# A change to a kernel

A Trainium2 kernel in Tile for eight cores. Each change is traced through the code before it is run; then its result is given, and at the end why.

## The inputs

From the reference program:

~~~python
D_MODEL = 1024
BATCH = 1
SEQ = 512
DEPTH = 2
N_GROUPS = 4
GROUP_WIDTH = D_MODEL // N_GROUPS
D_MIX = N_GROUPS * GROUP_WIDTH
HEAD_DIM = 64
N_HEADS_G = GROUP_WIDTH // HEAD_DIM
RWKV_LORA = 32
RWKV_DECAY_SCALE = math.exp(-0.5)
RWKV_LNX_EPS = 64e-5
RWKV_IN = 3 * GROUP_WIDTH + 2 * RWKV_LORA
RWKV_COLS = RWKV_IN + GROUP_WIDTH
BRANCH_COLS = 4 * GROUP_WIDTH
W_IN_COLS = RWKV_COLS + 3 * BRANCH_COLS
CONV_WIDTH = 3
MOBA_BLOCK = 256
MOBA_TOPK = 3
MOBA_QBLOCK = 128
RET_CHUNK = 128
REL_BUCKETS = 32
REL_MAX_DIST = 128
NORM_EPS = 1e-6
kernel_name = "hymba_style_rwkv7_conv_moba_retnet_hybrid"
_drawn_inputs = setup_float32
def setup_float32(seed: int = 0) -> dict:
    key = jax.random.key(0)
    ks = jax.random.split(key, 17)
    f32 = jnp.float32
    nrm = lambda k, shape: jax.random.normal(k, shape, f32)
    G, L = GROUP_WIDTH, RWKV_LORA
    return {
        "x": nrm(ks[0], (BATCH, SEQ, D_MODEL)),
        "norm_w": 1.0 + 0.02 * nrm(ks[1], (DEPTH, D_MODEL)),
        "w_in": nrm(ks[2], (DEPTH, D_MODEL, W_IN_COLS)) * D_MODEL ** -0.5,
        "w_out": nrm(ks[3], (DEPTH, D_MIX, D_MODEL)) * D_MIX ** -0.5,
        "rwkv_mu": jax.random.uniform(ks[4], (DEPTH, RWKV_IN), f32),
        "rwkv_w0": 0.5 * nrm(ks[5], (DEPTH, G)),
        "rwkv_w2": nrm(ks[6], (DEPTH, L, G)) * 0.5 * L ** -0.5,
        "rwkv_a0": 0.5 * nrm(ks[7], (DEPTH, G)),
        "rwkv_a2": nrm(ks[8], (DEPTH, L, G)) * 0.5 * L ** -0.5,
        "rwkv_k_k": 0.85 + 0.05 * nrm(ks[9], (DEPTH, G)),
        "rwkv_k_a": 1.0 + 0.05 * nrm(ks[10], (DEPTH, G)),
        "rwkv_r_k": 0.1 * nrm(ks[11], (DEPTH, N_HEADS_G, HEAD_DIM)),
        "rwkv_lnx_w": 1.0 + 0.02 * nrm(ks[12], (DEPTH, G)),
        "rwkv_lnx_b": 0.02 * nrm(ks[13], (DEPTH, G)),
        "conv_w": nrm(ks[14], (DEPTH, CONV_WIDTH, G)) * CONV_WIDTH ** -0.5,
        "rel_bias": 0.5 * nrm(ks[15], (REL_BUCKETS, N_HEADS_G)),
        "final_norm_w": 1.0 + 0.02 * nrm(ks[16], (D_MODEL,)),
    }
def setup_float32(seed=0):
    import zlib
    import numpy as np
    out = dict(_drawn_inputs(seed))
    spreads = {}
    factors = {'rwkv_k_k': 8.0,
     'rwkv_lnx_w': 6.953,
     'rwkv_lnx_b': 6.882,
     'final_norm_w': 8.165,
     'rel_bias': 3.522}
    for name, (base, spread) in spreads.items():
        noise = np.random.default_rng([zlib.crc32(name.encode()), seed]).standard_normal(out[name].shape)
        drawn = base * np.exp(spread * noise) if base else spread * noise
        out[name] = __import__('jax').numpy.asarray(drawn.astype(out[name].dtype))
    for name, factor in factors.items():
        out[name] = (out[name] * factor).astype(out[name].dtype)
    return out
def setup_inputs():
    return {k: jnp.asarray(v).astype(jnp.bfloat16) for k, v in setup_float32(0).items()}
~~~

## The kernel

This version passes the check below. Parts that the changes do not touch are left out, as marked.

~~~python
import math
import ml_dtypes
import numpy as np
import concourse.bass as bass
from concourse import mybir
bf = mybir.dt.bfloat16
f32 = mybir.dt.float32
ACT = mybir.ActivationFunctionType
OP = mybir.AluOpType
GROUPS = [list(range(8))]
T, D, L = 512, 1024, 2
C = 64
DECAY = math.exp(-0.5)
NEG = -1.0e30
NP_ = 14
(MU_R, MU_K, MU_V, MU_L, W0, A0, K_K, K_A, R_K, LNW, LNB, CW0, CW1, CW2) = range(NP_)
def input_shard_spec():
    hd = ("core_b", "hbm")
    return {
        "x": (None, ("core_a", "core_b", "hbm"), None),
        "rwkv_w0": (None, hd),
        "rwkv_w2": (None, None, hd),
# ... lines 23 to 32 left out
def _bucket(d):
    d = np.asarray(d)
    df = np.maximum(d, 1).astype(np.float32)
    large = 16 + (np.log(df / np.float32(16)) / np.float32(math.log(8.0)) * np.float32(16)).astype(np.int32)
    large = np.minimum(large, 31)
    return np.where(d < 16, d, large)
def _pack(parts, rows=128):
    offs, arrs, o = {}, [], 0
    for k, v in parts.items():
        offs[k] = (o, v.shape[1])
        arrs.append(v)
        o += v.shape[1]
    return offs, np.concatenate(arrs, 1).astype(ml_dtypes.bfloat16)
def _consts():
# ... lines 47 to 53 left out
    rw = {
# ... lines 55 to 58 left out
        "scanm": np.tile((np.arange(256) % 64 != 0).astype(np.float32), (128, 1)),
# ... lines 60 to 64 left out
    th = (1.0 / (10000.0 ** np.linspace(0.0, 1.0, 32, dtype=np.float32))).astype(np.float32)
# ... lines 66 to 68 left out
    at = {
        "flip": eye[::-1].copy(),
        "swp": swp,
        "cos": np.concatenate([np.ones((64, T)), cs], 0),
        "sin": np.concatenate([np.zeros((64, T)), sn], 0),
    }
# ... lines 75 to 82 left out
def _decay_tables():
    out = np.zeros((4, 128, T), np.float32)
    s = np.arange(128)[:, None]
    t = np.arange(T)[None, :]
    for h in range(4):
        lg = math.log(1.0 - 2.0 ** (-5.0 - h))
        out[h] = np.where(t >= s, np.exp(lg * np.maximum(t - s, 0)), 0.0)
    return out.reshape(512, T).astype(ml_dtypes.bfloat16)
def kernel(tc, ins, outs):
    nc = tc.nc
    V, S, G, PE = nc.vector, nc.scalar, nc.gpsimd, nc.tensor
    pid = nc.partition_id()
    (co, carr), (ro, rarr), (ao, aarr), oarr = _consts()
    NT = max(rarr.shape[1], aarr.shape[1])
# ... lines 97 to 110 left out
    SYNC = mybir.DependencyInfo(mybir.DependencyClass.Sync, mybir.DependencyReason.DATA)
    with contextlib.ExitStack() as es:
        pool = es.enter_context(tc.sbuf_pool(name="glob", bufs=1))
        dpool = es.enter_context(tc.tile_pool(name="dr", bufs=1, space=bass.MemoryType.DRAM))
        def sb(shape, dt, name):
            return pool.tile(shape, dt, name=name)
# ... lines 117 to 128 left out
        def load_nw(l, eng):
            src = ins["norm_w"][l] if l < 2 else ins["final_norm_w"]
            src = src[0:D]
            src = bass.AP(tensor=src.tensor, offset=src.offset, ap=[[512, 2], [0, 64], [1, 512]])
            return [eng.dma_start(out=nws[l][:], in_=src)]
# ... lines 134 to 136 left out
        K = {k: cst[:, o:o + n] for k, (o, n) in co.items()}
# ... lines 138 to 140 left out
        held = []
        def load_w(l, slots, eng, hold=False):
            wv = ins["w_in"][l].rearrange("(k p) c -> p k c", p=128)
            for q in slots:
                rwo = (0, None, 256, 1088, 512, 1344, 832, 1600, 1856)[q]
                ato = (2112, 3136, 2368, 3392, 2624, 3648, 2880, 3904, 2112)[q]
                if q == 1:
                    base = isat * (ato - 768) + isat * h64 + 768
                else:
                    base = h64 + isat * (ato - rwo) + rwo
                i = eng.dma_start(out=wts[l][:, :, q, :], in_=wv[:, :, bass.ds(base, 64)])
                if hold:
                    held.append(i)
        def load_wo(l):
            wov = ins["w_out"][l].rearrange("(a e c p) n -> e a p c n", a=2, e=2, c=4, p=64)
            for e in range(2):
                for a in range(2):
                    held.append(nc.sync.dma_start(out=wos[l][64 * e:64 * e + 64, 4 * a:4 * a + 4, :], in_=wov[e, a]))
# ... lines 159 to 173 left out
        def late_params():
            for p, v in ((LNW, "rwkv_lnx_w"), (LNB, "rwkv_lnx_b")):
                held.append(nc.gpsimd.dma_start(out=prow[:, p, :], in_=ins[v][:, :]))
            held.append(nc.gpsimd.dma_start(out=prow[:, R_K, :], in_=ins["rwkv_r_k"][:, 0, :]))
            held.append(nc.gpsimd.dma_start(out=prow[:, CW0:CW0 + 3, :], in_=ins["conv_w"][:, :, :]))
            held.append(V.tensor_copy(lw[64:128, :, :], lw[0:64, :, :]))
        dect = sb([128, 512], bf, "dect")
        bv = sb([1, 640], bf, "bv")
        bdram = dpool.tile([1, 640], bf, name="bdram")
# ... lines 183 to 187 left out
        cdg = [sb([128, 3, 128], bf, f"cdg{l}") for l in range(L)]
# ... lines 189 to 191 left out
        NOSYNC = mybir.DependencyInfo(mybir.DependencyClass.NoSync, mybir.DependencyReason.DATA)
        def prm_cols(psum, lo, hi):
            pps = psum([128, hi - lo, 2], bf)
            for i in range(lo, hi):
                for th in range(2):
                    PE.transpose(pps[64 * th:64 * th + 64, i - lo, :], prow[:, i, :], K["eye"][0:2, 0:2])
            V.tensor_copy(prm[:, lo:hi, :], pps[:])
        def params(psum):
            prm_cols(psum, 0, A0 + 1)
            V.tensor_scalar(omu[:], prm[:, 0:4, :], -1.0, 1.0, OP.mult, OP.add)
            V.tensor_scalar(hwa[:], prm[:, W0:A0 + 1, :], 0.5, None, OP.mult)
        def params2(psum):
            prm_cols(psum, A0 + 1, NP_)
            V.tensor_scalar(hka[:, 0, :], prm[:, K_A, :], 0.5, None, OP.mult)
            V.tensor_scalar(hka[:, 1, :], prm[:, K_A, :], -0.5, 1.0, OP.mult, OP.add)
        def warm(psum, n, rhs=None, after=None):
            if rhs is None:
                rhs = last_pl[0][:].rearrange("p b t -> p (b t)")
            wps_ = psum([128, math.prod(rhs.shape[1:])])
            for i in range(n):
                for d in range(2):
                    m = PE.matmul(wps_[64 * d:64 * d + 64, :], lhsT=K["eye"][:, 64 * d:64 * d + 64], rhs=rhs, start=True, stop=True)
                    if after is not None and i + d == 0:
                        tc.add_manual_dep(m.ins, after.ins.name, NOSYNC, reason="filler behind this")
        last_pl = [None]
        def bias_table(psum):
            for i, (a, b) in enumerate(((0, 512), (512, 640))):
                bps = psum([1, 512])
                PE.matmul(bps[:, 0:b - a], lhsT=rb[:], rhs=oneh[:, a:b], start=True, stop=True)
                S.copy(bv[:, a:b], bps[:, 0:b - a])
            nc.gpsimd.dma_start(out=bdram[:], in_=bv[:])
            bsrc = bdram[0:1, 0:512]
            bsrc = bass.AP(tensor=bsrc.tensor, offset=bsrc.offset, ap=[[1, 128], [1, 512]])
            return nc.gpsimd.dma_start(out=btab[:], in_=bsrc)
        hTs = [[sb([128, 8, 4, 64], bf, f"hT{l}{d}") for d in range(2)] for l in range(L)]
        ymine = sb([128, 512], bf, "ymine")
        yalls = [sb([128, 8, 64], bf, f"yall{l}") for l in range(L)]
        fin = [sb([128, 8, 256], bf, f"fin{d}") for d in range(2)]
# ... lines 230 to 234 left out
        QRI = sb([128, 4, 3, 64], bf, "QRI")
        ysq = sb([128, 4, 65], f32, "ysq")
        HPZ = sb([128, 4, 2, 64], f32, "HPZ")
# ... lines 238 to 241 left out
        def init_consts():
            V.memset(ysq[:, :, 64:65], 64e-5)
            V.memset(Pt[:, :, 0:1], 1.0)
            V.memset(halo[0:64, :], 0.0)
            V.memset(rsb[0:64, :], 1.0)
            V.memset(qsc[0:64, 0:1], 0.125)
            V.memset(qsc[64:128, 0:1], 1.0)
            V.memset(qsc[0:64, 1:2], 1.0)
            V.memset(qsc[64:128, 1:2], 0.125)
        def rstd(xh, name, psb, split=False):
            ss = [pool.tile([128, 1], f32, name=f"ss{name}{h}") for h in range(2)]
            nps = psb.tile([128, 1], f32, name="nps", tag="p0")
            for h in range(2):
                junk = pool.tile([128, 256], bf, name=f"junk{h}", tag=f"junk{h}")
                if split and h == 1:
                    V.scalar_tensor_tensor(junk[:], xh[h], 1.0, xh[h], OP.mult, OP.mult, accum_out=ss[h][:])
                else:
                    S.activation(junk[:], xh[h], ACT.Square, accum_out=ss[h][:])
                m = PE.matmul(nps[:], lhsT=pairt[:], rhs=ss[h][:], start=h == 0, stop=h == 1)
            warm(lambda sh: psb.tile(sh, f32, name='wm', tag='p2'), 5, K["eye"].unsqueeze(1).broadcast_to([128, 2, 128]), m)
            rst = pool.tile([128, 1], f32, name=f"rst{name}")
            ms = pool.tile([128, 1], f32, name=f"ms{name}")
            mi = V.tensor_scalar(ms[:], nps[:], 1e-6, None, OP.add)
            pw = G.tensor_tensor(rst[:], ms[:], mhalf[:, 0:1], OP.pow)
            return rst, mi, pw
        def boundary(xh, nw, name, psb, cc, sems, hT, split=False):
            xnw = [pool.tile([128, 256], bf, name=f"xnw{h}", tag=f"xnw{h}") for h in range(2)]
# ... lines 269 to 274 left out
            if not split:
                tc.add_manual_dep(x1.ins, mi.ins.name, NOSYNC, reason="the mean square goes first")
            rdg = pool.tile([128, 128], bf, name="rdg", tag="rdg")
            V.tensor_scalar(rdg[:], K["eye"], rst[:], None, OP.mult)
            tps = psb.tile([128, 4, 2, 64], f32, name="tps", tag="p1b")
# ... lines 280 to 282 left out
            for d in range(2):
                pl = pool.tile([128, 4, 64], bf, name=f"pl{d}{name}")
                c = (S.copy if d == 0 else V.tensor_copy)(pl[:], tps[:, :, d, :])
                pls.append((pl, c))
            for d in range(2):
                cc.remote_dma_broadcast_einops(
# ... lines 289 to 293 left out
            if not split:
                warm(lambda sh: psb.tile(sh, f32, name="wm", tag="p2"), 12, xs[:, 0:256], m2)
            return pls[1][1], pls[0][1], m2, pw
        def rwkv(l, open_exchange):
            hT = hTs[l]
            wt = wts[l]
            def hx(k, th):
                return hT[k // 4][:, 4 * th:4 * th + 4, k % 4, :]
            def P(i):
                return prm[:, i, l:l + 1]
            with contextlib.ExitStack() as e2:
                wp = e2.enter_context(tc.sbuf_pool(name=f"rw{l}", bufs=1))
                pp = e2.enter_context(tc.psum_pool(name=f"rp{l}", bufs=1))
                def w(name, shape=(128, 256), dt=bf):
                    return wp.tile(list(shape), dt, name=f"{name}_{l}")
                cnt = [0, 0]
                def ps(shape, dt=f32):
                    cnt[0] += 1
                    return pp.tile(shape, dt, name=f"ps{cnt[0]}_{l}", tag=f"b{cnt[0] % ring[0]}")
                ring = [6]
                def side(shape, dt=f32):
                    cnt[1] += 1
                    return pp.tile(shape, dt, name=f"sd{cnt[1]}_{l}", tag=f"s{cnt[1] % 2}")
                TH = (slice(0, 64), slice(64, 128))
                def proj(wfn, half, p):
                    for k in range(4 * half, 4 * half + 4):
                        for th in range(2):
                            PE.matmul(p[TH[th]], lhsT=wfn(k), rhs=hx(k, th), start=k == 0, stop=k == 7)
                def side_piece(q, k0, k1, p):
                    for k in range(k0, k1):
                        for th in range(2):
                            PE.matmul(p[TH[th]], lhsT=wt[:, k, q, :], rhs=hx(k, th), start=k == 0, stop=k == 7)
                def side_half(q, half, p):
                    proj(lambda k: wt[:, k, q, :], half, p)
                def mix(p, mi, out, eng=V):
                    t1 = wp.tile([128, 256], f32, name=f"mx{mi}_{l}")
                    S.activation(t1[:], p[:], ACT.Copy, scale=omu[:, mi, l:l + 1])
                    V.scalar_tensor_tensor(out[:, 1:256], p[:, 0:255], P(mi), t1[:, 1:256], OP.mult, OP.add)
                    V.tensor_copy(halo[64:128, mi:mi + 1], p[0:64, 255:256])
                    eng.tensor_scalar(out[:, 0:1], halo[:, mi:mi + 1], P(mi), t1[:, 0:1], OP.mult, OP.add)
                def v3(t):
                    return t[:].rearrange("p (c t) -> p c t", c=4)
                def dmm(out, lh, rh, start=True, stop=True, cs_=range(4)):
                    for c in cs_:
                        for th in range(2):
                            PE.matmul(out(TH[th], c), lhsT=lh(TH[th], c), rhs=rh(TH[th], c), start=start, stop=stop)
                mask4 = K["mask"].rearrange("p (a t) -> p a t", a=2).unsqueeze(1).broadcast_to([128, 4, 2, 64])
                maskl4 = K["maskl"].unsqueeze(1).broadcast_to([128, 4, 64])
                eye4 = K["eye64"].unsqueeze(1).broadcast_to([128, 4, 64])
                ey = K["eye"]
                if l == 0:
                    G.tensor_copy(QRI[:, :, 2, :], eye4)
                    G.memset(HPZ[:], 0.0)
                warm(ps, 13 if l == 0 else 12)
                man = tc.manual_schedule(engines={mybir.EngineType.PE, mybir.EngineType.Activation, mybir.EngineType.DVE, mybir.EngineType.Pool})
                man.__enter__()
                pk, lo, pr, pv = [ps([128, 256]) for _ in range(4)]
                for q, p in ((2, pk), (1, lo), (0, pr)):
                    side_half(q, 0, p)
                for q, p in ((2, pk), (1, lo), (0, pr)):
                    side_half(q, 1, p)
                side_half(4, 0, pv)
                if l == 0:
                    params(side)
                    params2(side)
                    warm(side, 4)
                lm, km, rm, vm = w("lm"), w("km"), w("rm"), w("vm")
                mix(pk, MU_K, km)
                mix(lo, MU_L, lm)
                pbc = side([128, 2, 256])
                pgh = side([128, 2, 256])
                pb, pc, pg, ph = pbc[:, 0], pbc[:, 1], pgh[:, 0], pgh[:, 1]
                side_half(3, 0, pb)
                sq = w("sq")
                S.activation(sq[:], km[:], ACT.Square, scale=P(K_K))
                nps = ps([128, 4])
                for c in range(4):
                    for th in range(2):
                        PE.matmul(nps[TH[th], c:c + 1], lhsT=sq[TH[th], 64 * c:64 * c + 64], rhs=K["blk"][TH[th], 64 * th:64 * th + 1], start=True, stop=True)
                ssb = w("ssb", (128, 4), f32)
                V.tensor_scalar(ssb[:], nps[:], 1e-24, None, OP.max)
                rin = w("rin", (128, 4))
                G.tensor_tensor(rin[:], ssb[:], mhalf[:], OP.pow)
                lt = w("lt")
                i = S.activation(lt[:], lm[:], ACT.Tanh)
                if l == 0:
                    late_loads(i)
# ... lines 381 to 383 left out
                for th in range(2):
                    PE.matmul(wps[TH[th], :], lhsT=lw[64 * th:64 * th + 32, l, :], rhs=lt[64 * th:64 * th + 32, :], start=True, stop=True,
                              tile_position=(64 * th, 64 * th))
                for th in range(2):
                    PE.matmul(aps[TH[th], :], lhsT=lw[64 * th + 32:64 * th + 64, l, :], rhs=lm[64 * th + 32:64 * th + 64, :], start=True, stop=True,
                              tile_position=(64 * th + 32, 64 * th))
                side_half(4, 1, pv)
                side_half(3, 1, pb)
                tw = w("tw", dt=f32)
                S.activation(tw[:], wps[:], ACT.Tanh, bias=hwa[:, 0, l:l + 1], scale=0.5)
                ta = w("ta")
                S.activation(ta[:], aps[:], ACT.Tanh, bias=hwa[:, 1, l:l + 1], scale=0.5)
                ff = w("ff")
                S.activation(ff[:], ta[:], ACT.Identity, bias=hka[:, 1, l:l + 1], scale=hka[:, 0, l:l + 1])
                sg = w("sg", dt=f32)
                V.tensor_scalar(sg[:], tw[:], 1.0, None, OP.add)
                cs = w("cs", dt=f32)
                V.tensor_tensor_scan(cs[:], K["scanm"], sg[:], 0.0, OP.mult, OP.add)
                cs3 = cs[:].rearrange("p (c t) -> p c t", c=4)
                rinv = ps([128, 256])
                for c in range(4):
                    for th in range(2):
                        PE.matmul(rinv[TH[th], 64 * c:64 * c + 64], lhsT=rin[TH[th], c:c + 1].broadcast_to([64, 64]), rhs=ey[TH[th], 64 * th:64 * th + 64], start=True, stop=True)
                kp = w("kp")
                G.tensor_tensor(kp[:], km[:], ff[:], OP.mult)
                pinv = w("pinv", (128, 4, 64), f32)
                S.activation(pinv[:], cs3, ACT.Exp, scale=0.5 * DECAY)
                S.activation(Pt[:, :, 1:65], cs3, ACT.Exp, scale=-0.5 * DECAY)
                side_half(5, 0, pc)
                side_half(5, 1, pc)
                side_half(6, 0, pg)
                side_half(6, 1, pg)
                kkn = w("kkn")
                V.scalar_tensor_tensor(kkn[:], km[:], P(K_K), rinv[:], OP.mult, OP.mult)
                abk = w("abk")
                V.scalar_tensor_tensor(abk[:], ta[:], 1.0, kkn[:], OP.add, OP.mult)
                nB = w("nB", (128, 4, 64))
                V.scalar_tensor_tensor(nB[:], v3(abk), -0.5, pinv[:], OP.mult, OP.mult)
                V.tensor_tensor(QRI[:, :, 0, :], v3(kkn), Pt[:, :, 0:64], OP.mult)
                Kt = w("Kt", (128, 4, 64))
                G.tensor_tensor(Kt[:], v3(kp), pinv[:], OP.mult)
                G.tensor_tensor(QRI[:, :, 1, :], v3(rm), Pt[:, :, 1:65], OP.mult)
                v1, v2 = w("v1", dt=f32), w("v2", (128, 257), f32)
                G.memset(v2[0:64, 0:1], 0.0)
                S.activation(v2[:, 1:257], pv[:], ACT.Copy, scale=P(MU_V))
                S.activation(v1[:], pv[:], ACT.Copy, scale=omu[:, MU_V, l:l + 1])
                G.tensor_copy(v2[64:128, 0:1], v2[0:64, 256:257])
                G.tensor_tensor(vm[:], v1[:], v2[:, 0:256], OP.add)
                pbs, tcg, pcs, c3 = w("pbs"), w("tcg"), w("pcs"), w("c3")
                tg = w("tg")
                cc_ = w("cc", (128, 258))
                cu = w("cu", (128, 258))
                n1p, ntp = ps([128, 4, 64]), ps([128, 4, 64])
                dmm(lambda s, c: n1p[s, c], lambda s, c: QRI[s, c, 0, :], lambda s, c: nB[s, c])
                dmm(lambda s, c: ntp[s, c], lambda s, c: nB[s, c], lambda s, c: QRI[s, c, 0, :])
                N1, NT = w("N1", (128, 4, 64)), w("NT", (128, 4, 64))
                V.tensor_tensor(N1[:], n1p[:], maskl4, OP.mult)
                V.tensor_tensor(NT[:], ntp[:], mask4[:, :, 0, :], OP.mult)
                S.copy(pbs[:], pb)
                S.copy(cc_[:, 2:258], pc)
                side_half(7, 0, ph)
                Ktok = w("Ktok", (128, 4, 64))
                MB = w("MB", (128, 4, 2, 64))
                def tok_major(dst, src):
                    t_ = ps([128, 4, 64], bf)
                    for c in range(4):
                        for th in range(2):
                            PE.transpose(t_[TH[th], c, :], src[TH[th], c, :], ey[TH[th], 64 * th:64 * th + 64])
                    S.copy(dst, t_[:])
                def arb():
                    ab_ = ps([128, 4, 64])
                    dmm(lambda s, c: ab_[s, c], lambda s, c: nB[s, c], lambda s, c: QRI[s, c, 1, :])
                    V.tensor_tensor(MB[:, :, 0, :], ab_[:], mask4[:, :, 1, :], OP.mult)
                X0 = w("X0", (128, 4, 2, 64))
                xprev = [X0[:, 0:2]]
                xa = lambda s, c: X0[s, c]
                def square(lev, Pn, PT_):
                    q1 = ps([128, 4, 64])
                    dmm(lambda s, c: q1[s, c], lambda s, c: Pn[s, c, :], lambda s, c: PT_[s, c, :])
                    P1 = w(f"P1{lev}", (128, 4, 64))
                    V.tensor_copy(P1[:], q1[:])
                    P0 = None
                    if lev < 4:
                        q0 = ps([128, 4, 64])
                        dmm(lambda s, c: q0[s, c], lambda s, c: PT_[s, c, :], lambda s, c: Pn[s, c, :])
                        P0 = w(f"P0{lev}", (128, 4, 64))
                        S.copy(P0[:], q0[:])
                    return P0, P1
                def apply(lev, xacc, PT_):
                    xpa, xpb = ps([128, 2, 2, 64]), ps([128, 2, 2, 64])
                    na, nb = w(f"Xa{lev}", (128, 2, 2, 64)), w(f"Xb{lev}", (128, 2, 2, 64))
                    for c in range(4):
                        for th in range(2):
                            s = TH[th]
                            o = (xpa, xpb)[c // 2][s, c % 2]
                            PE.matmul(o, lhsT=PT_[s, c, :], rhs=xacc(s, c), start=True, stop=c < 2)
                            if c >= 2:
                                PE.matmul(o, lhsT=ey[s, 64 * th:64 * th + 64], rhs=xacc(s, c), start=False, stop=True)
                    V.tensor_tensor(na[:], xpa[:], xprev[0], OP.add)
                    S.copy(nb[:], xpb[:])
                    xprev[0] = na[:]
                    return lambda s, c: (na, nb)[c // 2][s, c % 2]
                Pn, PT_ = N1, NT
                Pq = square(0, Pn, PT_)
                MK = w("MK", (128, 4, 2, 64))
                kps = ps([128, 4, 2, 64])
                dmm(lambda s, c: kps[s, c], lambda s, c: Kt[s, c], lambda s, c: QRI[s, c, 0:2, :])
                V.tensor_tensor(MK[:, :, 0, :], kps[:, :, 0, :], mask4[:, :, 0, :], OP.mult)
                tq = ps([128, 4, 64], bf)
                for c in range(4):
                    for th in range(2):
                        PE.transpose(tq[TH[th], c, :], QRI[TH[th], c, 0, :], ey[TH[th], 64 * th:64 * th + 64])
                S.copy(X0[:, :, 0, :], tq[:])
                Vt = w("Vt", (128, 4, 64))
                tv = ps([128, 4, 64])
                vm3 = v3(vm)
                for c in range(4):
                    for th in range(2):
                        PE.matmul(tv[TH[th], c, :], lhsT=vm3[TH[th], c, :], rhs=K["vcen"][TH[th], :], start=True, stop=True)
                S.copy(Vt[:], tv[:])
                Pq1 = square(1, *Pq)
                av = ps([128, 4, 64])
                dmm(lambda s, c: av[s, c], lambda s, c: MK[s, c, 0, :], lambda s, c: Vt[s, c, :])
                S.copy(X0[:, :, 1, :], av[:])
                side_piece(7, 4, 8, ph)
                rk, gs = w("rk"), w("gs")
                gl, bg, bon = w("gl"), w("bg"), w("bon")
                G.tensor_tensor(rk[:], rm[:], kp[:], OP.mult)
                V.tensor_tensor(MK[:, :, 1, :], kps[:, :, 1, :], mask4[:, :, 1, :], OP.mult)
                for lev in range(5):
                    nxt = Pq1 if lev == 0 else square(lev + 1, *Pq) if lev < 4 else None
                    xa = apply(lev, xa, PT_)
                    PT_ = Pq[1]
                    Pq = nxt
                    if lev == 0:
                        tok_major(Ktok[:], Kt)
                        G.tensor_scalar(rblk[l][:], K["blk"], P(R_K), None, OP.mult)
                        for j in range(3):
                            G.tensor_scalar(cdg[l][:, j, :], K["eye"], P(CW0 + j), None, OP.mult)
                    if lev == 1:
                        tok_major(MB[:, :, 1, :], nB)
                        arb()
                    if lev == 2:
                        S.activation(tg[:], pg, ACT.Tanh, scale=0.5)
                        V.tensor_tensor(cu[:, 2:258], ph, cc_[:, 2:258], OP.mult)
                        G.memset(cu[0:64, 0:2], 0.0)
                        G.tensor_copy(cu[64:128, 0:2], cu[0:64, 256:258])
                    if lev == 3:
                        V.scalar_tensor_tensor(gs[:], tg[:], 1.0, pg, OP.add, OP.mult)
                        G.tensor_scalar(gl[:], gs[:], P(LNW), 0.5, OP.mult, OP.mult)
                    if lev == 4 and l == 0:
                        open_exchange()
                    if lev == 1:
                        pcg_ = side([128, 2, 256])
                        pcg, bo = pcg_[:, 0], pcg_[:, 1]
                    if lev >= 1:
                        side_piece(8, 2 * lev - 2, 2 * lev, pcg)
                    if lev == 4:
                        S.activation(tcg[:], pcg, ACT.Tanh, scale=0.5)
                        V.scalar_tensor_tensor(pcs[:], tcg[:], 1.0, pcg, OP.add, OP.mult)
                xa = apply(5, xa, PT_)
                def ZW(s, c, a):
                    return xa(s, c)[:, a, :]
                gfa, gfb = ps([128, 2, 2, 64]), ps([128, 2, 2, 64])
                FGa = w("FGa", (128, 2, 2, 64))
                FGb = w("FGb", (128, 2, 2, 64))
                SG = w("SG", (128, 4, 2, 64))
                def gfmm(c):
                    for th in range(2):
                        s = TH[th]
                        o = (gfa, gfb)[c // 2][s, c % 2]
                        PE.matmul(o, lhsT=ZW(s, c, 0), rhs=MB[s, c, :, :], start=True, stop=c < 2)
                        if c >= 2:
                            PE.matmul(o, lhsT=ey[s, 64 * th:64 * th + 64], rhs=QRI[s, c, 1:3, :], start=False, stop=True)
                gfmm(0)
                gfmm(1)
                hp = ps([128, 4, 64])
                for c in range(4):
                    for th in range(2):
                        s = TH[th]
                        PE.matmul(hp[s, c], lhsT=Ktok[s, c, :], rhs=Vt[s, c, :], start=True, stop=False)
                        PE.matmul(hp[s, c], lhsT=MB[s, c, 1, :], rhs=ZW(s, c, 1), start=False, stop=True)
                gfmm(2)
                gfmm(3)
                V.tensor_tensor(FGa[:], gfa[:], QRI[:, 0:2, 1:3, :], OP.add)
                V.tensor_tensor(HPZ[:, :, 0, :], hp[:], Pt[:, :, 64:65].broadcast_to([128, 4, 64]), OP.mult)
                S.copy(FGb[:], gfb[:])
                def FG(s, c, a):
                    return (FGa, FGb)[c // 2][s, c % 2, a, :]
                g0 = ps([128, 64])
                for th in range(2):
                    PE.matmul(g0[TH[th], :], lhsT=FG(TH[th], 0, 1), rhs=ey[TH[th], 64 * th:64 * th + 64], start=True, stop=True)
                S.activation(SG[:, 1, 1, :], g0[:], ACT.Copy, scale=Pt[:, 0, 64:65])
                V.tensor_copy(SG[:, 1, 0, :], HPZ[:, 0, 0, :])
                PE.matmul(bo, lhsT=rblk[l][:], rhs=rk[:], start=True, stop=True)
                cvp = side([128, 256])
                for j in range(3):
                    PE.matmul(cvp[:], lhsT=cdg[l][:, j, :], rhs=cu[:, j:j + 256], start=j == 0, stop=j == 2)
                yT = pp.tile([128, 4, 64], f32, name=f"yT_{l}", tag="b4")
                yp = pp.tile([128, 4, 64], f32, name=f"yp_{l}", tag="b5")
                ring[0] = 4
                def yterm(n, th, c):
                    s = TH[th]
                    first = c == 0 and n == 0
                    last = n == (1 if th == 0 and c == 0 else 2)
                    a, b = ((lambda: (MK[s, c, 1, :], Vt[s, c, :])), (lambda: (MB[s, c, 0, :], ZW(s, c, 1))), (lambda: (FG(s, c, 0), Sx(th, c))))[n]()
                    PE.matmul(yp[s, c], lhsT=a, rhs=b, start=first, stop=last, skip_group_check=True)
                    PE.matmul(yT[s, c], lhsT=b, rhs=a, start=first, stop=last, skip_group_check=True)
                H1 = TH[1]
                S1 = w("S1", (128, 4, 64))
                def Sx(th, c):
                    return SG[TH[0], c, 0, :] if th == 0 else S1[TH[1], c, :]
                for j in (1, 2):
                    sp = ps([128, 2, 64])
                    for th in range(2):
                        PE.matmul(sp[TH[th]], lhsT=FG(TH[th], j, 1), rhs=SG[TH[th], j], start=True, stop=True)
                    V.scalar_tensor_tensor(SG[:, j + 1], sp[:], Pt[:, j, 64:65], HPZ[:, j], OP.mult, OP.add)
                    if j == 1:
                        V.scalar_tensor_tensor(c3[:], cvp[:], 0.5, pbs[:], OP.mult, OP.mult)
                    if j == 2:
                        V.tensor_tensor(bon[:], bo, vm[:], OP.mult)
                        G.tensor_scalar(bon[:], bon[:], P(LNB), 0.5, OP.add, OP.mult)
                        G.tensor_tensor(bg[:], bon[:], gs[:], OP.mult)
                    if j == 1:
                        for th in range(2):
                            G.tensor_tensor(ymine[64:128, 256 * th:256 * th + 256], c3[TH[th], :], pcs[TH[th], :], OP.mult)
                    for c in range(4):
                        for th in range(2):
                            yterm(j - 1, th, c)
                    warm(ps, 2, Vt[:].rearrange("p c t -> p (c t)"))
                sp = ps([128, 64])
                PE.matmul(sp[0:64], lhsT=FG(TH[0], 3, 1), rhs=SG[TH[0], 3, 0, :], start=True, stop=True)
                V.scalar_tensor_tensor(S1[64:128, 0, :], sp[0:64, :], Pt[0:64, 3, 64:65], HPZ[0:64, 3, 0, :], OP.mult, OP.add)
                gt = ps([128, 3, 64], bf)
                for j in range(3):
                    PE.transpose(gt[H1, j, :], SG[H1, j + 1, 1, :], ey[H1, 64:128])
                GT = w("GT", (128, 3, 64))
                S.copy(GT[H1], gt[H1])
                for c in range(1, 4):
                    yterm(2, 0, c)
                warm(ps, 2, Vt[:].rearrange("p c t -> p (c t)"))
                sa = ps([128, 3, 64])
                for j in range(3):
                    PE.matmul(sa[H1, j, :], lhsT=GT[H1, j, :], rhs=S1[H1, 0, :], start=True, stop=True)
                V.tensor_tensor(S1[H1, 1:4, :], sa[H1], SG[H1, 1:4, 0, :], OP.add)
                warm(ps, 2, SG[:, 2:4].rearrange("p c a t -> p (c a t)"))
                for c in range(4):
                    yterm(2, 1, c)
                S.activation(ysq[:, :, 0:64], yp[:], ACT.Square, scale=0.125)
                st = w("st", (128, 4), f32)
                V.tensor_reduce(st[:], ysq[:], mybir.AxisListType.X, OP.add)
                yr = w("yr", (128, 4))
                G.tensor_tensor(yr[:], st[:], mhalf[:], OP.pow)
                warm(ps, 8, SG[:, 2:4].rearrange("p c a t -> p (c a t)"))
                yg = w("yg", dt=f32)
                V.tensor_tensor(yg[:], yT[:].rearrange("p c t -> p (c t)"), gl[:], OP.mult)
                rbp = ps([128, 256])
                for c in range(4):
                    for th in range(2):
                        PE.matmul(rbp[TH[th], 64 * c:64 * c + 64], lhsT=yr[TH[th], c:c + 1].broadcast_to([64, 64]), rhs=ey[TH[th], 64 * th:64 * th + 64], start=True, stop=True)
                y1 = w("y1")
                V.tensor_tensor(y1[:], yg[:], rbp[:], OP.mult)
                for th in range(2):
                    V.tensor_tensor(ymine[0:64, 256 * th:256 * th + 256], y1[TH[th], :], bg[TH[th], :], OP.add)
                warm(ps, 10, yr[:].unsqueeze(2).broadcast_to([128, 4, 64]))
                man.__exit__(None, None, None)
        def attn(l, open_exchange):
            hT = hTs[l]
            wt = wts[l]
            with contextlib.ExitStack() as e2:
                wp = e2.enter_context(tc.sbuf_pool(name=f"at{l}", bufs=1))
                pp = e2.enter_context(tc.psum_pool(name=f"ap{l}", bufs=1))
                def w(name, shape=(128, 512), dt=bf):
                    return wp.tile(list(shape), dt, name=f"{name}_{l}")
                cnt = [0]
                ring = [0]
                def ps(shape, dt=f32):
                    cnt[0] += 1
                    return pp.tile(shape, dt, name=f"as{cnt[0]}_{l}", tag=f"b{cnt[0] % 7}")
                U = slice(64, 128)
                man = tc.manual_schedule(engines={mybir.EngineType.PE, mybir.EngineType.Activation, mybir.EngineType.DVE, mybir.EngineType.Pool})
                man.__enter__()
                if l == 0:
                    late_loads(bias_table(ps))
                warm(ps, 11 if l == 0 else 12)
                hall = lambda k: hT[k // 4][:, :, k % 4, :]
                def proj_half(p, q, half):
                    for k in range(4 * half, 4 * half + 4):
                        PE.matmul(p[:], lhsT=wt[:, k, 2 * q:2 * q + 2, :].rearrange("p a b -> p (a b)"), rhs=hall(k), start=k == 0, stop=k == 7)
# ... lines 673 to 677 left out
                qr, kr = w("qr"), w("kr")
                S.activation(qr[:], pq[:], ACT.Copy, scale=qsc[:, 0:1])
                S.activation(kr[:], pk[:], ACT.Copy, scale=qsc[:, 1:2])
                def rot_a(r, name):
                    sp = ps([128, 512])
                    PE.matmul(sp[U, :], lhsT=K["swp"][U, 64:128], rhs=r[U, :], start=True, stop=True)
                    t1, t2 = w(name + "1"), w(name + "2")
                    G.tensor_tensor(t1[U, :], r[U, :], K["cos"][U, :], OP.mult)
                    V.tensor_tensor(t2[U, :], sp[U, :], K["sin"][U, :], OP.mult)
                    return t1, t2
                def rot_b(t, name):
                    ro = w(name + "3")
                    V.tensor_tensor(ro[U, :], t[0][U, :], t[1][U, :], OP.add)
                    return ro
                pvt = ps([128, 4, 128])
                def vproj(tt):
                    for k in range(8):
                        for e in range(2):
                            PE.matmul(pvt[64 * e:64 * e + 64, tt, :], lhsT=hT[k // 4][:, 2 * tt + e, k % 4, :], rhs=wt[:, k, 4:6, :], start=k == 0, stop=k == 7)
                scs, mxs, exs, ens = {}, {}, {}, {}
                PT = w("PT", (128, 4, 512))
                def score(i):
                    n = 128 * (i + 1)
                    sc = ps([128, 512])
                    PE.matmul(sc[:, 0:n], lhsT=K["flip"], rhs=btab[:, 512 - n:512], start=True, stop=False)
                    PE.matmul(sc[:, 0:n], lhsT=qr[0:64, 128 * i:128 * i + 128], rhs=kr[0:64, 0:n], start=False, stop=True)
                    scs[i] = sc
                def soft(i):
                    n = 128 * (i + 1)
                    mx = w(f"mx{i}", (128, 1), f32)
                    V.tensor_reduce(mx[:], scs[i][:, 0:n], mybir.AxisListType.X, OP.max, negate=True)
                    ex = w(f"ex{i}", (128, n))
                    sm = w(f"sm{i}", (128, 1), f32)
                    S.activation(ex[:], scs[i][:, 0:n], ACT.Exp, bias=mx[:], accum_out=sm[:])
                    exs[i] = (ex, sm)
                def normp(i):
                    n = 128 * (i + 1)
                    ex, sm = exs[i]
                    rc = w(f"rc{i}", (128, 1), f32)
                    V.reciprocal(rc[:], sm[:])
                    en = w(f"en{i}", (128, n))
                    V.tensor_scalar(en[:], ex[:], rc[:], None, OP.mult)
                    ens[i] = en
                def trans(i):
                    tp = ps([128, 4, 128], bf)
                    for kb in range(i + 1):
                        PE.transpose(tp[:, kb, :], ens[i][:, 128 * kb:128 * kb + 128], K["eye"])
                    (V.tensor_copy if i % 2 == 0 else S.copy)(PT[:, 0:i + 1, 128 * i:128 * i + 128], tp[:, 0:i + 1, :])
                tq_ = rot_a(qr, "rq")
                vproj(0)
# ... lines 728 to 737 left out
                vt = w("vt", (128, 4, 128))
                S.copy(vt[:], pvt[:])
                RT = w("RT", (128, 4, 512))
                for kb in range(4):
# ... lines 742 to 753 left out
                po = pp.tile([128, 512], f32, name=f"po_{l}", tag="b7")
# ... lines 755 to 764 left out
                rv = w("rv", (128, 4), f32)
                V.tensor_scalar(rv[:], vp[:], 1.0 / 64, 1e-6, OP.mult, OP.add)
                rr = w("rr", (128, 4))
                G.tensor_tensor(rr[:], rv[:], mhalf[:], OP.pow)
# ... lines 769 to 774 left out
                tg = w("tg")
                S.activation(tg[:], pg[:], ACT.Tanh, scale=0.5)
                gs = w("gs")
                V.scalar_tensor_tensor(gs[:], tg[:], 1.0, pg[:], OP.add, OP.mult)
                for kb in range(4):
                    PE.matmul(po[0:64, 128 * kb:512], lhsT=vt[:, kb, 0:64], rhs=PT[:, kb, 128 * kb:512], start=kb == 0, stop=kb == 3)
                rbp = ps([128, 512])
                for i in range(4):
                    PE.matmul(rbp[U, 128 * i:128 * i + 128], lhsT=rr[:, i:i + 1].broadcast_to([128, 64]), rhs=K["eye"], start=True, stop=True)
                S.copy(rsb[U, :], rbp[U, :])
                y1 = w("y1")
                V.tensor_tensor(y1[:], po[:], rsb[:], OP.mult)
                V.scalar_tensor_tensor(ymine[:], y1[:], 0.5, gs[:], OP.mult, OP.mult)
                warm(ps, 34, PT[:, 0, 0:512])
                man.__exit__(None, None, None)
        init_consts()
        with tc.collective(replica_groups=GROUPS, shared_outs=[hTs[0][0][:], hTs[0][1][:]], sems=2) as cc:
            plc, plc0, m2, pw = boundary([xs[:, 0:256], xs[:, 256:512]], nws[0], "0", psb, cc, cc.sems, hTs[0], split=True)
        for p, v in ((K_K, "rwkv_k_k"), (K_A, "rwkv_k_a")):
            i = nc.gpsimd.dma_start(out=prow[:, p, :], in_=ins[v][:, :])
            tc.add_manual_dep(i.ins, pw.ins.name, NOSYNC, reason="behind the first norm")
        late_params()
        load_w(0, [3, 5], nc.sync, hold=True)
        held.append(nc.sync.dma_start(out=tcst[:, NT1:NT], in_=tdram[bass.ds(isat * 128, 128), NT1:NT]))
        load_w(0, [6, 7, 8], nc.sync, hold=True)
        held.append(nc.sync.dma_start(out=dect[:], in_=ddram[bass.ds((pid % 4) * 128, 128), :]))
        held.extend(load_nw(1, nc.sync))
        def late_loads(after):
            n = len(held)
            load_wo(0)
            load_w(1, [1, 2, 0, 4, 3, 5, 6, 7, 8], nc.sync, hold=True)
            held.extend(load_nw(2, nc.sync))
            load_wo(1)
            for i in held[n:]:
                tc.add_manual_dep(i.ins, after.ins.name, SYNC, reason="behind the loads of this layer")
        for i in held:
            tc.add_manual_dep(i.ins, plc.ins.name, SYNC, reason="after the first exchange starts")
        psb0.__exit__(None, None, None)
        plf = last_pl[0]
        def layers(mixer, cc):
# ... lines 815 to 817 left out
            def open_exchange():
                cc.remote_dma_broadcast_einops(first[:], warmup8[:], remote_sem=cc.sems[6], repeat="R p f -> S p R f")
                cc.wait_inc(cc.sems[6], 16, acquire=[first[:]])
            for l in range(L):
                mixer(l, open_exchange)
                yall = yalls[l]
                cc.remote_dma_broadcast_einops(yall[:], ymine[:], remote_sem=cc.sems[l], rearrange="R p (S t) -> S p R t")
                cc.wait_inc(cc.sems[l], 16, acquire=[yall[:]])
                psbc = tc.psum_pool(name=f"psb{l + 1}{an}", bufs=1)
                psb = psbc.__enter__()
                ops_ = [psb.tile([128, 256], f32, name=f"ops{h}", tag=("p1", "p3")[h]) for h in range(2)]
                for h in range(2):
                    for n, xa in enumerate(xadd):
                        for d in range(2):
                            PE.matmul(ops_[h][64 * d:64 * d + 64, :], lhsT=K["eye"][:, 64 * d:64 * d + 64], rhs=xa[h], start=n == 0, stop=False)
                for h in range(2):
                    for r in range(8):
# ... lines 835 to 837 left out
                warm(lambda sh: psb.tile(sh, f32, name="wm", tag="p2"), 2, xs[:, 0:256], m)
                xh = [o[:] for o in ops_]
                if l == 0:
                    pc1, pc0, _, _ = boundary(xh, nws[1], f"1{an}", psb, cc, cc.sems[2:4], hTs[1])
                    his, los = [], []
                    for h in range(2):
                        xhi = sb([128, 256], bf, f"xhi{h}{an}")
                        c = S.copy(xhi[:], xh[h])
                        tc.add_manual_dep(c.ins, pc0.ins.name, NOSYNC, reason="behind the exchange")
                        xlo = sb([128, 256], bf, f"xlo{h}{an}")
                        c = V.tensor_tensor(xlo[:], xh[h], xhi[:], OP.subtract)
                        tc.add_manual_dep(c.ins, pc1.ins.name, NOSYNC, reason="behind the exchange")
                        his.append(xhi[:])
                        los.append(xlo[:])
                    xadd = [his, los]
                else:
                    rst, _, _ = rstd(xh, f"2{an}", psb)
                    for d in range(2):
# ... lines 856 to 871 left out
~~~

## The check

Each version is built for the chip and then run in the instruction-level simulator with its race detector on. The run must end, and the outputs must be finite and agree with the reference within bounds. A version can fail by a data race, a semaphore race, a deadlock, NaN or inf, wrong values, a read of memory that it has not written, or a refusal by the build. The simulator fills memory that was never written with NaN and refuses most reads of bytes that still belong to an earlier tile. Tile gives a tile its slot at its first write; tiles of one tag take their slots in the order in which the code first writes them, while other ready work may be reordered; a deadlock over slots is found when the kernel is built. The race detector takes semaphore waits and drains, with what follows from them, as order. Queue order serves between TensorE's matmuls and transposes, except in the row-tile case below; on another engine it does not order a compute instruction's write after an earlier compute instruction's read, whatever the distance. It also counts as data races, when nothing orders them, two engines on one PSUM bank and 32-partition quadrant, reads included; two matmuls from different row tiles of one tiling mode into one bank and quadrant; and two Pool instructions in which different Q7 cores both read or both write the same 16 partitions, the cores being counted from each operand's start partition. A wait on an engine's compute instruction covers its earlier compute instructions. Most reads of SBUF or PSUM bytes last written under another tensor's name are refused, padding included.

## Change 1, to the kernel above

~~~diff
--- before.py
+++ after.py
@@ -436,12 +436,23 @@
                 n1p, ntp = ps([128, 4, 64]), ps([128, 4, 64])
                 dmm(lambda s, c: n1p[s, c], lambda s, c: QRI[s, c, 0, :], lambda s, c: nB[s, c])
                 dmm(lambda s, c: ntp[s, c], lambda s, c: nB[s, c], lambda s, c: QRI[s, c, 0, :])
+                MK = w("MK", (128, 4, 2, 64))
+                kps = ps([128, 4, 2, 64])
+                dmm(lambda s, c: kps[s, c], lambda s, c: Kt[s, c], lambda s, c: QRI[s, c, 0:2, :])
+                S.copy(pbs[:], pb)
+                S.copy(cc_[:, 2:258], pc)
                 N1, NT = w("N1", (128, 4, 64)), w("NT", (128, 4, 64))
                 V.tensor_tensor(N1[:], n1p[:], maskl4, OP.mult)
                 V.tensor_tensor(NT[:], ntp[:], mask4[:, :, 0, :], OP.mult)
-                S.copy(pbs[:], pb)
-                S.copy(cc_[:, 2:258], pc)
-                side_half(7, 0, ph)
+                V.tensor_tensor(MK[:, :, 0, :], kps[:, :, 0, :], mask4[:, :, 0, :], OP.mult)
+                Vt = w("Vt", (128, 4, 64))
+                tv = ps([128, 4, 64])
+                vm3 = v3(vm)
+                for c in range(4):
+                    for th in range(2):
+                        PE.matmul(tv[TH[th], c, :], lhsT=vm3[TH[th], c, :], rhs=K["vcen"][TH[th], :], start=True, stop=True)
+                S.copy(Vt[:], tv[:])
+                side_piece(7, 0, 2, ph)
                 Ktok = w("Ktok", (128, 4, 64))
                 MB = w("MB", (128, 4, 2, 64))
                 def tok_major(dst, src):
@@ -483,38 +494,26 @@
                     S.copy(nb[:], xpb[:])
                     xprev[0] = na[:]
                     return lambda s, c: (na, nb)[c // 2][s, c % 2]
-                Pn, PT_ = N1, NT
-                Pq = square(0, Pn, PT_)
-                MK = w("MK", (128, 4, 2, 64))
-                kps = ps([128, 4, 2, 64])
-                dmm(lambda s, c: kps[s, c], lambda s, c: Kt[s, c], lambda s, c: QRI[s, c, 0:2, :])
-                V.tensor_tensor(MK[:, :, 0, :], kps[:, :, 0, :], mask4[:, :, 0, :], OP.mult)
+                Ps = [(N1, NT), square(0, N1, NT)]
+                av = ps([128, 4, 64])
+                dmm(lambda s, c: av[s, c], lambda s, c: MK[s, c, 0, :], lambda s, c: Vt[s, c, :])
                 tq = ps([128, 4, 64], bf)
                 for c in range(4):
                     for th in range(2):
                         PE.transpose(tq[TH[th], c, :], QRI[TH[th], c, 0, :], ey[TH[th], 64 * th:64 * th + 64])
-                S.copy(X0[:, :, 0, :], tq[:])
-                Vt = w("Vt", (128, 4, 64))
-                tv = ps([128, 4, 64])
-                vm3 = v3(vm)
-                for c in range(4):
-                    for th in range(2):
-                        PE.matmul(tv[TH[th], c, :], lhsT=vm3[TH[th], c, :], rhs=K["vcen"][TH[th], :], start=True, stop=True)
-                S.copy(Vt[:], tv[:])
-                Pq1 = square(1, *Pq)
-                av = ps([128, 4, 64])
-                dmm(lambda s, c: av[s, c], lambda s, c: MK[s, c, 0, :], lambda s, c: Vt[s, c, :])
+                side_piece(7, 2, 4, ph)
                 S.copy(X0[:, :, 1, :], av[:])
-                side_piece(7, 4, 8, ph)
+                Ps.append(square(1, *Ps[1]))
+                V.tensor_copy(X0[:, :, 0, :], tq[:])
+                V.tensor_tensor(MK[:, :, 1, :], kps[:, :, 1, :], mask4[:, :, 1, :], OP.mult)
+                side_piece(7, 4, 6, ph)
                 rk, gs = w("rk"), w("gs")
                 gl, bg, bon = w("gl"), w("bg"), w("bon")
                 G.tensor_tensor(rk[:], rm[:], kp[:], OP.mult)
-                V.tensor_tensor(MK[:, :, 1, :], kps[:, :, 1, :], mask4[:, :, 1, :], OP.mult)
                 for lev in range(5):
-                    nxt = Pq1 if lev == 0 else square(lev + 1, *Pq) if lev < 4 else None
-                    xa = apply(lev, xa, PT_)
-                    PT_ = Pq[1]
-                    Pq = nxt
+                    xa = apply(lev, xa, Ps[lev][1])
+                    if lev < 3:
+                        Ps.append(square(lev + 2, *Ps[lev + 2]))
                     if lev == 0:
                         tok_major(Ktok[:], Kt)
                         G.tensor_scalar(rblk[l][:], K["blk"], P(R_K), None, OP.mult)
@@ -533,15 +532,9 @@
                         G.tensor_scalar(gl[:], gs[:], P(LNW), 0.5, OP.mult, OP.mult)
                     if lev == 4 and l == 0:
                         open_exchange()
-                    if lev == 1:
-                        pcg_ = side([128, 2, 256])
-                        pcg, bo = pcg_[:, 0], pcg_[:, 1]
-                    if lev >= 1:
-                        side_piece(8, 2 * lev - 2, 2 * lev, pcg)
-                    if lev == 4:
-                        S.activation(tcg[:], pcg, ACT.Tanh, scale=0.5)
-                        V.scalar_tensor_tensor(pcs[:], tcg[:], 1.0, pcg, OP.add, OP.mult)
-                xa = apply(5, xa, PT_)
+                    if lev == 0:
+                        side_piece(7, 6, 8, ph)
+                xa = apply(5, xa, Ps[5][1])
                 def ZW(s, c, a):
                     return xa(s, c)[:, a, :]
                 gfa, gfb = ps([128, 2, 2, 64]), ps([128, 2, 2, 64])
@@ -575,10 +568,12 @@
                     PE.matmul(g0[TH[th], :], lhsT=FG(TH[th], 0, 1), rhs=ey[TH[th], 64 * th:64 * th + 64], start=True, stop=True)
                 S.activation(SG[:, 1, 1, :], g0[:], ACT.Copy, scale=Pt[:, 0, 64:65])
                 V.tensor_copy(SG[:, 1, 0, :], HPZ[:, 0, 0, :])
+                pcg = side([128, 256])
+                cvb = side([128, 2, 256])
+                cvp, bo = cvb[:, 0], cvb[:, 1]
                 PE.matmul(bo, lhsT=rblk[l][:], rhs=rk[:], start=True, stop=True)
-                cvp = side([128, 256])
                 for j in range(3):
-                    PE.matmul(cvp[:], lhsT=cdg[l][:, j, :], rhs=cu[:, j:j + 256], start=j == 0, stop=j == 2)
+                    PE.matmul(cvp, lhsT=cdg[l][:, j, :], rhs=cu[:, j:j + 256], start=j == 0, stop=j == 2)
                 yT = pp.tile([128, 4, 64], f32, name=f"yT_{l}", tag="b4")
                 yp = pp.tile([128, 4, 64], f32, name=f"yp_{l}", tag="b5")
                 ring[0] = 4
@@ -599,18 +594,15 @@
                         PE.matmul(sp[TH[th]], lhsT=FG(TH[th], j, 1), rhs=SG[TH[th], j], start=True, stop=True)
                     V.scalar_tensor_tensor(SG[:, j + 1], sp[:], Pt[:, j, 64:65], HPZ[:, j], OP.mult, OP.add)
                     if j == 1:
-                        V.scalar_tensor_tensor(c3[:], cvp[:], 0.5, pbs[:], OP.mult, OP.mult)
+                        V.scalar_tensor_tensor(c3[:], cvp, 0.5, pbs[:], OP.mult, OP.mult)
                     if j == 2:
                         V.tensor_tensor(bon[:], bo, vm[:], OP.mult)
                         G.tensor_scalar(bon[:], bon[:], P(LNB), 0.5, OP.add, OP.mult)
                         G.tensor_tensor(bg[:], bon[:], gs[:], OP.mult)
-                    if j == 1:
-                        for th in range(2):
-                            G.tensor_tensor(ymine[64:128, 256 * th:256 * th + 256], c3[TH[th], :], pcs[TH[th], :], OP.mult)
                     for c in range(4):
                         for th in range(2):
                             yterm(j - 1, th, c)
-                    warm(ps, 2, Vt[:].rearrange("p c t -> p (c t)"))
+                    side_half(8, j - 1, pcg)
                 sp = ps([128, 64])
                 PE.matmul(sp[0:64], lhsT=FG(TH[0], 3, 1), rhs=SG[TH[0], 3, 0, :], start=True, stop=True)
                 V.scalar_tensor_tensor(S1[64:128, 0, :], sp[0:64, :], Pt[0:64, 3, 64:65], HPZ[0:64, 3, 0, :], OP.mult, OP.add)
@@ -629,6 +621,7 @@
                 warm(ps, 2, SG[:, 2:4].rearrange("p c a t -> p (c a t)"))
                 for c in range(4):
                     yterm(2, 1, c)
+                S.activation(tcg[:], pcg[:], ACT.Tanh, scale=0.5)
                 S.activation(ysq[:, :, 0:64], yp[:], ACT.Square, scale=0.125)
                 st = w("st", (128, 4), f32)
                 V.tensor_reduce(st[:], ysq[:], mybir.AxisListType.X, OP.add)
@@ -637,6 +630,9 @@
                 warm(ps, 8, SG[:, 2:4].rearrange("p c a t -> p (c a t)"))
                 yg = w("yg", dt=f32)
                 V.tensor_tensor(yg[:], yT[:].rearrange("p c t -> p (c t)"), gl[:], OP.mult)
+                V.scalar_tensor_tensor(pcs[:], tcg[:], 1.0, pcg[:], OP.add, OP.mult)
+                for th in range(2):
+                    V.tensor_tensor(ymine[64:128, 256 * th:256 * th + 256], c3[TH[th], :], pcs[TH[th], :], OP.mult)
                 rbp = ps([128, 256])
                 for c in range(4):
                     for th in range(2):
~~~

### Trace

1. The diff, hunk by hunk.
 - Hunk 1: `MK` and `kps` move up behind `ntp`; the copies to `pbs` and `cc_` go before the masks; `MK[:, :, 0, :]`, `tv` and `Vt` move up; `side_half(7, 0, ph)` becomes `side_piece(7, 0, 2, ph)`. Tags of the `ps` ring are touched.
 - Hunk 2: the pairs go into a list `Ps`; `av` goes before `tq`; `square(1, ...)` goes before the copy of `tq`, which moves from ScalarE to VectorE, and before the `MK[:, :, 1, :]` read of `kps`; pieces of `ph` are spread out; the level loop now applies first and squares afterwards.
 - Hunk 3: the eighth projection leaves the loop; `side_piece(7, 6, 8, ph)` runs at level 0.
 - Hunk 4: `pcg` and `cvb` (holding `cvp` and `bo`) become new `side` tiles.
 - Hunk 5: the Pool products into `ymine[64:128]` go; `warm` is replaced by `side_half(8, j - 1, pcg)`.
 - Hunks 6 and 7: `tcg`, `pcs` and the `ymine[64:128]` products come late, on ScalarE and VectorE.

2. Hunk 1, operands. `kps` reads `Kt` and `QRI[:, :, 0:2, :]`. These are written earlier by `G.tensor_tensor(Kt[:], ...)`, by VectorE for index 0 and by Pool for index 1, under the same names. `tv` reads `vm`, written by Pool just above. `kps` has 4*2*64 = 512 fp32, exactly one 2 KiB bank. Every new first read has an earlier writer.

3. Is `ph` still accumulated in full? The pieces are k = 0-1, 2-3, 4-5, 6-7, with start at k = 0 and stop at k = 7. The bank is shared with `pg`, whose group was finished by `side_half(6, 1, pg)`. The Trainium skill's PSUM page says `first_mm` clears bits and not data, so `pg` keeps its values. The first read of `ph` is `cu` at level 2, after the last piece at level 0. The sum is whole.

4. Do the powers in `Ps` line up? `Ps[0]` = (N1, NT), `Ps[1]` = square 0, `Ps[2]` = square 1. Level 0 applies `Ps[0][1]` and appends square 2 of `Ps[2]`; level 1 appends square 3; level 2 appends square 4 of `Ps[4]`, whose P0 is None, as `Ps[5]`. Levels 3 and 4 append nothing. `apply(5, xa, Ps[5][1])` uses P1 of square 4. The before version had the same sequence of applied powers, so the values agree.

5. The ring of `ps` tags in hunks 1 and 2. `tag=f"b{cnt[0] % ring[0]}"` with `ring = [6]`, one slot per tag since the pool has `bufs=1`. The lines 381 to 383 are left out, so the absolute number is not certain, but differences are. Call the count of `kps` n:
 - `kps` n, `tv` n+1
 - square 0: `q1` n+2, `q0` n+3
 - `av` n+4, `tq` n+5
 - square 1: `q1` n+6, `q0` n+7.
 `side_piece` draws no `ps` tile, and no `warm(ps, ...)` stands between. n+6 has the same tag as n, so `q1` of square 1 takes the slot of `kps`.

6. Is `kps` finished with by then? Its readers are `V.tensor_tensor(MK[:, :, 0, :], kps[:, :, 0, :], ...)` in hunk 1, and `V.tensor_tensor(MK[:, :, 1, :], kps[:, :, 1, :], ...)`, which now stands after `Ps.append(square(1, *Ps[1]))`. So the second read comes later in the code than the first write of the tile that wants the slot.

7. The orders, written out. Inside square 1, VectorE has `V.tensor_copy(P1[:], q1[:])`; then follow `V.tensor_copy(X0[:, :, 0, :], tq[:])` and then the second read of `kps`. TensorE's matmuls into `q1` need the slot, which is released only after all readers of `kps`. The read of `kps` stands behind the P1 copy on VectorE. The P1 copy needs the `q1` matmuls. The circle is: `q1` matmuls, slot, `MK` 1, VectorE order, P1 copy, `q1` matmuls.

8. Could the VectorE instructions be taken out of order, so the `kps` read goes first? It has no data dependence on square 1, so a free scheduler could. But this region runs under `tc.manual_schedule(engines={... PE, Activation, DVE, Pool})`, entered before the projections and left at `man.__exit__`. Its name and its engine set say that the written order of those engines stands. With that order the circle cannot be broken.

9. Check against the passing code, by the same count. There `kps` is followed by `tq` +1, `tv` +2, square 1 +3 and +4, `av` +5, and the first `xpa` of level 0 at +6. The `MK` 1 read stood before the loop, thus before that +6 tile. The old order therefore respects a ring of six exactly; the new one moves `kps` ahead of `tv`, square 0 and `av`, and the +6 tile becomes `q1` of square 1 while the read stays behind it.

10. Other tags there. `q0` of square 1 (n+7) takes the slot of `tv`, whose reader `S.copy(Vt[:], tv[:])` is earlier. `q1` of square 0 (n+2) takes the slot of n-4, a tile from before `n1p` (n-2) whose readers would be earlier ones. `xpa` and `xpb` of level 0 (n+8, n+9) follow the reads of square 0's tiles. Square 2's `q1` (n+10) takes `av`'s slot, read by the `X0` copy above; `q0` (n+11) takes `tq`'s, read before the loop. Only the `kps` slot fails.

11. Hunks 3 to 5, side tags. `pcg` takes the tag of `pbc`, because `side` alternates two tags and `pbc`, `pgh` were the last two. `pb` and `pc` are read by the ScalarE copies long before. `cvb` takes the tag of `pgh`, whose `pg` and `ph` readers are at levels 2 and 3. The `bo` group is a single matmul and is complete before `cvp` starts, so clearing bits in the shared bank costs nothing. `side_half(8, 0)` and `(8, 1)` cover k 0-7.

12. Hunks 6 and 7. `tcg` reads `pcg` after both halves; `pcs` needs `tcg`; both products write `ymine[64:128]` from `c3` and `pcs` at equal start partitions, 0 with 0 and 64 with 64. All are SBUF operands on VectorE. The exchange in `layers` reads `ymine` afterwards, as a tracked tile.

13. Weighing. Everything but the `kps` slot closes. The circle in step 7 rests on printed lines and does not depend on the hidden count; it appears in the first layer of the `rwkv` mixer, and the check finds a deadlock over slots at build time. The remaining doubt is whether the manual order could let VectorE take the later read first. The forecast is a deadlock.

Verdict before the run: it deadlocks (chance of passing: 7 in 100).

### Result

The version deadlocked.

~~~text
concourse.bass_interp.DeadlockException: Deadlock detected!
Tile ps18_0_658 (needed by I-659, InstMatmult from kernel.py::339) is waiting for a slot of tag 'b0' of pool 'rp0' (bufs=1); all of that tag's slots are held by ps12_0_579.
If the tiles on a line above must be live at the same time, raise bufs= for their tag or give some of them another tag.
Core 0, ins I-660, InstMatmult from kernel.py::339 deadlocked waiting for instruction I-659, InstMatmult from kernel.py::339 to start in instruction I-660
Core 0, ins I-661, InstMatmult from kernel.py::339 deadlocked waiting for instruction I-660, InstMatmult from kernel.py::339 to start in instruction I-661
Core 0, ins I-663, InstMatmult from kernel.py::339 deadlocked waiting for instruction I-662, InstMatmult from kernels/tile_own_a
~~~

## Trying a fix

Steps 5 to 7 found it: `ps12_0_579` is `kps`, `ps18_0_658` is `q1` of square 1, both tag 'b0'. The last `kps` read, into `MK[:, :, 1, :]`, must stand before `Ps.append(square(1, *Ps[1]))`; that keeps every tag and both early groups.

~~~diff
--- before.py
+++ after.py
@@ -504,7 +504,7 @@
                 side_piece(7, 2, 4, ph)
                 S.copy(X0[:, :, 1, :], av[:])
+                V.tensor_tensor(MK[:, :, 1, :], kps[:, :, 1, :], mask4[:, :, 1, :], OP.mult)
                 Ps.append(square(1, *Ps[1]))
                 V.tensor_copy(X0[:, :, 0, :], tq[:])
-                V.tensor_tensor(MK[:, :, 1, :], kps[:, :, 1, :], mask4[:, :, 1, :], OP.mult)
                 side_piece(7, 4, 6, ph)
                 rk, gs = w("rk"), w("gs")
~~~

Both reads of `kps` now precede the first write of `ps18` in VectorE's order, so its slot comes free. Counted on, every later `ps` tile up to the shortened ring finds its predecessor's readers earlier in the code, `tq` included, which is followed by `ps23`. The side tags also close. The remaining risk is a race or wrong value in the late `pcg`, `cvb` or `ymine` code that the build stop hid; it looks small. Chance of passing: 90 in 100.

The patched version passed the check.

The pass confirms that the circle is gone and that the side tags and the late `pcg`, `cvb` and `ymine` code hold in the check; the patched version was not run on a chip. The patch cures the fault. It puts one VectorE read ahead of the P1 copy of square 1 and keeps the rest of the change. "must stand before" is too strong: by step 7 the read has only to come ahead of the P1 copy of square 1 on VectorE, and another tag for `kps` would also break the circle. The first write of `ps18` is a TensorE matmul, so it has no place in "VectorE's order"; what the patch changes there is that the read comes ahead of that copy.

## Why change 1 failed

The ring is in the code (`cnt[0] % ring[0]`, `bufs=1`): a slot is freed only after the last access to its tile, so under the manual schedule that access must not stand behind an instruction of its own engine that waits for the tile six draws later. Here the P1 copy of square 1 was such an instruction. In the passing kernel the tile six draws after `kps` was `xpa` of level 0, and the last read of `kps` stood before the loop.

On a chip. The build stops while the instructions are being ordered, so no program exists and nothing reaches a chip.

The trace in hindsight. The forecast of a deadlock was right, and steps 5 to 7 decided it. The message confirms the distance of six draws and settles the count that step 5 left open.

Step 9 is false where it says the new order "moves `kps` ahead of `tv`, square 0 and `av`". In the passing kernel `kps` already preceded `tv` (+2) and `av` (+5); only the two tiles of square 0 changed sides. Step 1 likewise lists square 1 standing before the `MK[:, :, 1, :]` read as a change, but it stood before that read in the passing kernel too, where its `q1` was only three draws after `kps` and took another tag.

Step 8 took the meaning of the manual schedule from its name. The deadlock fits that order, and so does the pass of the patched version, which differs only in where that read is written.

To carry over. When a change moves a PSUM tile earlier in a ring of tags, or moves one of its reads later, count the draws up to the next tile of the same tag and check that every read of the old tile is written before the first write of that one. That is enough for the slot when the old tile's last access is a read and no `If`, loop or `tc.block()` starts or ends between the uses of the two tiles; a read written later closes a circle when something that it waits for, or that stands ahead of it in its engine's fixed order, needs the new tile.
